# A change to a kernel

A Trainium2 kernel in raw Bass. Each change is traced through the code before it is run; then its result is given, and at the end why.

## The inputs

From the reference program:

~~~python
D_MODEL = 1024
BATCH = 1
SEQ = 512
DEPTH = 2
D_MIX = 2 * D_MODEL
D_CONV = D_MIX // 2
CONV_GROUPS = 16
SHORT_CONV = 3
D_SSM = D_MIX - D_CONV
SSM_HEADDIM = 64
SSM_HEADS = D_SSM // SSM_HEADDIM
SSM_GROUPS = 2
SSM_STATE = 128
SSM_CONV = 4
SSM_CHUNK = 128
D_XBC = D_SSM + 2 * SSM_GROUPS * SSM_STATE
D_IN = 3 * D_CONV + D_SSM + D_XBC + SSM_HEADS
SPLITS = [D_CONV, 2 * D_CONV, 3 * D_CONV, 3 * D_CONV + D_SSM, 3 * D_CONV + D_SSM + D_XBC]
PEER_HEADS = 8
PEER_KEYS = 128
PEER_EXPERTS = PEER_KEYS * PEER_KEYS
PEER_TOPK = 16
PEER_DHALF = 128
PEER_BLOCK = 128
PLE_DIM = 256
EPS = 1e-6
kernel_name = "hymba_conv_ssd_peer_trunk"
_drawn_inputs = setup_inputs
def setup_inputs(seed: int = 0) -> dict:
    key = jax.random.key(seed)
    ks = jax.random.split(key, 24)
    f32 = jnp.float32
    nrm = lambda k, shape, scale: (jax.random.normal(k, shape, f32) * scale).astype(f32)
    gain = lambda k, shape: 1.0 + 0.05 * jax.random.normal(k, shape, f32)
    dt0 = jnp.exp(jax.random.uniform(ks[7], (DEPTH, SSM_HEADS), f32) * (jnp.log(0.1) - jnp.log(0.001)) + jnp.log(0.001))
    return {
        "x": nrm(ks[0], (BATCH, SEQ, D_MODEL), 1.0),
        "p": nrm(ks[1], (DEPTH, BATCH, SEQ, PLE_DIM), 1.0),
        "norm_mix_w": gain(ks[2], (DEPTH, D_MODEL)),
        "w_in": nrm(ks[3], (DEPTH, D_MODEL, D_IN), D_MODEL ** -0.5),
        "conv_w": nrm(ks[4], (DEPTH, SHORT_CONV, D_CONV), SHORT_CONV ** -0.5),
        "mconv_w": nrm(ks[5], (DEPTH, SSM_CONV, D_XBC), SSM_CONV ** -0.5),
        "mconv_b": nrm(ks[6], (DEPTH, D_XBC), 0.01),
        "dt_bias": dt0 + jnp.log(-jnp.expm1(-dt0)),
        "a_log": jnp.log(jax.random.uniform(ks[8], (DEPTH, SSM_HEADS), f32, 1.0, 16.0)),
        "d_skip": gain(ks[9], (DEPTH, SSM_HEADS)),
        "conv_norm_w": gain(ks[10], (DEPTH, D_CONV)),
        "ssd_norm_w": gain(ks[11], (DEPTH, D_SSM)),
        "w_out": nrm(ks[12], (DEPTH, D_MIX, D_MODEL), D_MIX ** -0.5),
        "norm_ffn_w": gain(ks[13], (DEPTH, D_MODEL)),
        "peer_wq": nrm(ks[14], (DEPTH, D_MODEL, PEER_HEADS * 2 * PEER_DHALF), D_MODEL ** -0.5),
        "peer_keys": nrm(ks[15], (DEPTH, PEER_HEADS, 2, PEER_KEYS, PEER_DHALF), PEER_DHALF ** -0.5),
        "peer_u": nrm(ks[16], (DEPTH, PEER_EXPERTS, D_MODEL), D_MODEL ** -0.5),
        "peer_v": nrm(ks[17], (DEPTH, PEER_EXPERTS, D_MODEL), PEER_HEADS ** -0.5),
        "norm_ple_w": gain(ks[18], (DEPTH, D_MODEL)),
        "w_ple_gate": nrm(ks[19], (DEPTH, D_MODEL, D_MODEL), D_MODEL ** -0.5),
        "w_ple": nrm(ks[20], (DEPTH, PLE_DIM, D_MODEL), PLE_DIM ** -0.5),
        "final_norm_w": gain(ks[21], (D_MODEL,)),
    }
def setup_inputs(seed=0):
    import zlib
    import numpy as np
    out = dict(_drawn_inputs(seed))
    spreads = {}
    factors = {'mconv_b': 2.74, 'norm_ple_w': 4.253}
    for name, (base, spread) in spreads.items():
        noise = np.random.default_rng([zlib.crc32(name.encode()), seed]).standard_normal(out[name].shape)
        drawn = base * np.exp(spread * noise) if base else spread * noise
        out[name] = __import__('jax').numpy.asarray(drawn.astype(out[name].dtype))
    for name, factor in factors.items():
        out[name] = (out[name] * factor).astype(out[name].dtype)
    return out
~~~

## The kernel

This version passes the check below. Parts that the changes do not touch are left out, as marked.

~~~python
from contextlib import ExitStack
import concourse.bass as bass
from concourse import mybir
F32 = mybir.dt.float32
I32 = mybir.dt.int32
U32 = mybir.dt.uint32
ALU = mybir.AluOpType
ACT = mybir.ActivationFunctionType
AX = mybir.AxisListType
P = 128
EPS = 1e-6
NEG = -3.0e38
GELU_C = 0.7978845608028654
GELU_A = 0.044715
TOP_STAGES = 12
VEC_PER_ROUND = 399
SCA_PER_ROUND = 8
class Signal:
    def __init__(self, sem, per_turn, early=None, head=0):
        self.sem, self.per_turn, self.head = sem, per_turn, head
        self.early = per_turn if early is None else early
    def at(self, turn, n):
        if isinstance(turn, int):
            return min(turn, 2) * self.early + max(turn - 2, 0) * self.per_turn + n + self.head
        return turn * self.per_turn + (2 * self.early - 2 * self.per_turn + n + self.head)
class Steps:
    def __init__(self, per_round):
        self.n, self.per_round = 0, per_round
    def one(self):
        self.n += 1
        return 1
    def so_far(self, turn):
        if isinstance(turn, int):
            return self.n
        return turn * self.per_round + (self.n - 2 * self.per_round)
def expert_rows():
    out, slot = [], 0
    count = {"u": 0, "vector": 0, "tensor": 0}
    def row(kind, b, k):
        nonlocal slot
        who = "u" if kind == "u" else ("vector" if (k % 4 == 3 if b == 0 else k % 2 == 1) else "tensor")
        count[who] += 1
        out.append((who, b, k, slot, count[who]))
        slot += 1
    lead = 12
    for k in range(P):
        row("u", 0, k)
    out.append(("w1", 0, 0, 0, 0))
    for k in range(2):
        row("u", 1, k)
    out.append(("w2", 0, 0, 0, 0))
    for k in range(2, lead):
        row("u", 1, k)
    for k in range(lead, P):
        row("u", 1, k)
        row("v", 0, k - lead)
    out.append(("w1", 1, 0, 0, 0))
    for k in range(P - lead, P - lead + 2):
        row("v", 0, k)
    out.append(("w2", 1, 0, 0, 0))
    for k in range(P - lead + 2, P):
        row("v", 0, k)
    out.append(("add", 0, 0, 0, 0))
    for k in range(P):
        row("v", 1, k)
    out.append(("add", 1, 0, 0, 0))
    return out, count
def schedule(entries, stages):
    total = sum(w for _, w in stages)
    upto, done = {}, 0.0
    for name, w in stages:
        done += w
        upto[name] = round(entries * done / total)
    return upto
def over(ap, axis, n):
    a = ap.unsqueeze(axis)
    shape = list(a.shape)
    shape[axis] = n
    return a.to_broadcast(shape)
def trunk(nc, x, p, norm_mix_w, w_in, conv_w, mconv_w, mconv_b, dt_bias, a_log, d_skip, conv_norm_w,
          ssd_norm_w, w_out, norm_ffn_w, peer_wq, peer_keys, peer_u, peer_v, norm_ple_w, w_ple_gate,
          w_ple, final_norm_w, out):
    D = x.shape[2]
    SEQ = x.shape[1]
    DEPTH = p.shape[0]
    KT = D // P
    NBLK = SEQ // P
    HB = 2
    HALVES = NBLK // HB
    T = HB * P
    D_IN = w_in.shape[2]
    HEADS = dt_bias.shape[1]
    HD = D // HEADS
    HG = HEADS // 2
    CONV_K, MCONV_K = conv_w.shape[1], mconv_w.shape[1]
    XT = mconv_b.shape[1] // P
    PH, KEYS, EXPERTS = peer_keys.shape[1], peer_keys.shape[3], peer_u.shape[1]
    TOPK = 16
    J = 2 * PH
    assert SEQ == 2 * T and DEPTH == 2
    SLOTS = PH * TOPK
    PLE = p.shape[3]
    PT = PLE // P
    NW = 512
    TPU = NW // P
    IN_COLS = [D, D + NW, 2 * D, 2 * D + NW, 0, NW, 3 * D, 3 * D + NW] + [4 * D + NW * i for i in range(XT // TPU)]
    U_IN = 0
    U_OUT = len(IN_COLS)
    U_Q = U_OUT + 4
    U_PLE = U_Q + 4
    UNITS = U_PLE + 4
    EVEN = U_PLE - U_PLE // 2
    ODD = U_PLE // 2
    R_CONV = 0
    R_MCONV = R_CONV + CONV_K * KT
    R_MB = R_MCONV + MCONV_K * XT
    R_CN = R_MB + XT
    R_SN = R_CN + KT
    ROWS = R_SN + KT
    SMALL = 16 * 9
    RING = 8
    SUMS = 448
    BODY = 2 * RING
    entries, n_rows = expert_rows()
    tensor_rows = [sum(e[0] == "tensor" and e[1] <= b for e in entries) for b in range(HB)]
    vector_rows = [sum(e[0] == "vector" and e[1] <= b for e in entries) for b in range(HB)]
    diag_groups = [(0, 4 * q, 1, 3) for q in range(P // 4)] + [(1, 8 * q, 2, 4) for q in range(P // 8)]
    group_of, group_end, at = {}, [], 0
# ... lines 129 to 133 left out
    embed_stages = [("e_norm.a", 5), ("e_norm.b", 5), ("e_norm.c", 4), ("e0.0", 7), ("e0.1", 7), ("e1", 4), ("e2.0", 7), ("e2.1", 7), ("e3", 4), ("e4", 6)]
    mix_stages = [("norm0.a", 5), ("norm0.b", 5), ("norm0.c", 4), ("dt", 3)] + [(f"in{u}.{m}", 3.6) for u in range(U_OUT) for m in range(TPU)]
    mix_stages += [("cum0", 4), ("cum1", 4)] + [(f"ssd{i}{x}", w) for i in range(4) for x, w in (("a", 6), ("b", 6), ("c", 5))]
    mix_stages += [("post0", 4), ("post1", 4)] + [(f"out{i}.{b}", 7) for i in range(4) for b in range(HB)]
    mix_stages += [("norm1.a", 5), ("norm1.b", 5), ("norm1.c", 4)] + [(f"q{i}.{m}", 3.6) for i in range(4) for m in range(TPU)] + [("keys", 5), ("score", 5)]
    mix_stages += [(f"top{b}.{j}", 5) for b in range(HB) for j in range(TOP_STAGES)] + [("end", 1)]
    UPTO = {"mix": schedule(len(entries), mix_stages), "both": schedule(len(entries), embed_stages + mix_stages),
            "embed": schedule(len(entries), embed_stages + [("end", 300)])}
    with ExitStack() as c:
        def sb(name, shape, dt=F32):
            return c.enter_context(nc.sbuf_tensor(name, shape, dt))
        def ps(name, shape):
            return c.enter_context(nc.psum_tensor(name, shape, F32))
        def sem(name):
            return c.enter_context(nc.semaphore(name))
# ... lines 149 to 151 left out
        xf = sb("xf", [P, HB, D])
# ... lines 153 to 159 left out
        etmp = sb("etmp", [P, TPU, T])
        state = sb("state", [P, HEADS, HD])
        ring = sb("ring", [P, RING, D])
        junk = sb("junk", [P, 2, D])
        CONV_IN = KT * (CONV_K - 1 + T)
        XBC_IN = XT * (MCONV_K - 1 + T)
        arena = sb("arena", [P, 12 * D + CONV_IN + XBC_IN])
        def region(k0, shape):
            n = 1
            for s in shape:
                n *= s
            flat = arena[:, k0 * D:k0 * D + n]
            if len(shape) == 1:
                return flat
            names = "abc"[:len(shape)]
            sizes = {names[i]: shape[i] for i in range(1, len(shape))}
            return flat.rearrange(f"p ({' '.join(names)}) -> p {' '.join(names)}", **sizes)
# ... lines 177 to 188 left out
        xfn = region(12, [HB, D])
# ... lines 190 to 205 left out
        fin = sb("fin", [P, 2, NBLK])
# ... lines 207 to 228 left out
        idx_u = sb("idx_u", [P, HB, SLOTS], I32)
        gsum = sb("gsum", [P, PH])
        gate = sb("gate", [P, HB, SLOTS])
        act = sb("act", [P, HB, SLOTS])
        gl = sb("gl", [P, HB, SLOTS])
        idx_c = sb("idx_c", [P, HB, SLOTS], I32)
        gate_c = sb("gate_c", [P, HB, SLOTS])
# ... lines 236 to 303 left out
        tv_exp = Signal(sem("s_gate_exp"), 2)
        eidx_done = Signal(sem("s_eidx"), 2)
        idx_done = Signal(sem("s_idx"), 2)
        s_row = [sem(f"s_row{r}") for r in range(RING)]
        ROWS_PER_TURN = 2 * T // RING
        handed = Signal(sem("s_handed"), 1)
        used = {"u": Signal(sem("s_u_used"), n_rows["u"]), "vector": Signal(sem("s_v_added"), n_rows["vector"]),
                "tensor": Signal(sem("s_v_multiplied"), n_rows["tensor"])}
        gelu_raw = Signal(sem("s_gelu_raw"), 2)
        gelu_exp = Signal(sem("s_gelu_exp"), 2)
        w_done = Signal(sem("s_weights"), 2)
        diag_done = Signal(sem("s_diag"), len(diag_groups))
        added = Signal(sem("s_block_added"), 2)
        held = sem("s_held")
# ... lines 318 to 321 left out
        turn_end = sem("s_turn_end")
# ... lines 323 to 325 left out
        s_finsq = sem("s_final_sumsq")
        s_out = sem("s_out")
        def turn_barrier(eng, turn):
            eng.drain()
            eng.sem_inc(turn_end, 1)
            eng.wait_ge(turn_end, (turn + 1) * 5)
            eng.sem_inc(held, 1)
        x_v = x.rearrange("o (b p) d -> p (o b) d", p=P)
        out_v = out.rearrange("o (b p) d -> p (o b) d", p=P)
# ... lines 335 to 350 left out
        def _(sp):
            def stream(src, par, turn, pos):
                if pos >= 2:
                    sp.wait_ge(proj.sem, proj.at(turn, pos - 1))
                    sp.sem_inc(held, 1)
                sp.dma_start(wbuf[:, par, 0:src.shape[1], :], src).then_inc(w_in_sem[par].sem, 16)
            def load_gain(row):
                sp.dma_start(gain[:, :], row.to_broadcast([P, D])).then_inc(gains.sem, 16)
            def embed(turn, half, layer, pos0):
                load_gain(norm_ple_w[layer:layer + 1, :])
                sp.dma_start(ptok[:, :, :], p_v[:, bass.ds(half * HB + layer * NBLK, HB), :]).then_inc(p_in.sem, 16)
                for i in range(4):
                    n, g = divmod(i, 2)
                    view, kt = ((wg_v, KT), (wp_v, PT))[g]
                    stream(view[:, layer * kt:(layer + 1) * kt, n * NW:(n + 1) * NW], i % 2, turn, pos0 + i)
            def mix(turn, half, layer, early):
                pos0 = 0 if early else 4
                norms = 0 if early else 1
                def load_unit(u):
                    if u < U_OUT:
                        src = win_v[:, layer * KT:(layer + 1) * KT, IN_COLS[u]:IN_COLS[u] + NW]
                    elif u < U_Q:
                        n, g = divmod(u - U_OUT, 2)
                        src = wout_v[:, (2 * layer + g) * KT:(2 * layer + g + 1) * KT, n * NW:(n + 1) * NW]
                    else:
                        n = u - U_Q
                        src = wq_v[:, layer * KT:(layer + 1) * KT, n * NW:(n + 1) * NW]
                    stream(src, u % 2, turn, pos0 + u)
                if not early:
                    sp.wait_ge(xns.sem, xns.at(turn, 2))
                    sp.sem_inc(held, 1)
                load_gain(norm_mix_w[layer:layer + 1, :])
                load_unit(0)
                for r0, n, view in rows:
                    sp.dma_start(params[r0:r0 + n, :], view[layer * n:(layer + 1) * n, :]).then_inc(small.sem, 16)
                sp.dma_start(wdt[:, :, :], win_v[:, layer * KT:(layer + 1) * KT, D_IN - HEADS:D_IN]).then_inc(small.sem, 16)
                sp.dma_start(dtb[:, :], dt_bias[layer:layer + 1, :].to_broadcast([P, HEADS])).then_inc(small.sem, 16)
                sp.dma_start(alog[:, :], a_log[layer:layer + 1, :].to_broadcast([P, HEADS])).then_inc(small.sem, 16)
                sp.dma_start(dall[:, :], d_skip[layer:layer + 1, :].to_broadcast([P, HEADS])).then_inc(small.sem, 16)
                for u in range(1, U_OUT):
                    load_unit(u)
                sp.wait_ge(xns.sem, xns.at(turn, norms * HB + 2))
                sp.sem_inc(held, 1)
                load_gain(norm_ffn_w[layer:layer + 1, :])
                for u in range(U_OUT, U_Q):
                    load_unit(u)
                sp.wait_ge(out_used.sem, out_used.at(turn, 4))
                sp.sem_inc(held, 1)
                sp.dma_start(keys.rearrange("p q d -> p (q d)"), keys_v[layer * P:(layer + 1) * P, :]).then_inc(keys_in.sem, 16)
                for u in range(U_Q, U_PLE):
                    load_unit(u)
# ... lines 402 to 416 left out
            for b in range(NBLK):
                sp.wait_ge(s_fin, b + 1)
                sp.dma_start(out_v[:, b, :], ring[:, b, :]).then_inc(s_out, 16)
            sp.wait_ge(s_out, 16 * NBLK)
        @block.gpsimd
        def _(g):
            g.memset(ident[:, :], 0.0).then_inc(s_const, 1)
            g.memset(ones[:, :], 1.0).then_inc(s_const, 1)
            g.iota(iota_i[:, :], pattern=[[1, TOPK]], base=0, channel_multiplier=0).then_inc(s_const, 1)
            g.wait_ge(s_const, 3)
            g.affine_select(out=ident[:, :], in_=ident[:, :], compare_op=ALU.not_equal, fill=1.0, base=0,
                            pattern=[[-1, P]], channel_multiplier=1).then_inc(s_const, 1)
            g.affine_select(out=causalT[:, :], in_=ones[:, :], compare_op=ALU.is_ge, fill=0.0, base=0,
                            pattern=[[1, P]], channel_multiplier=-1).then_inc(s_const, 1)
            g.wait_ge(s_const, 5)
            turn_barrier(g, 0)
            with g.Fori(0, 2 * HALVES) as bgt:
                g.wait_ge(handed.sem, handed.at(bgt, 1))
                g.sem_inc(held, 1)
                consumer = {}
                for who, b, k, slot, nth in entries:
                    if who not in used:
                        continue
                    if who == "tensor" and group_of[b, k][1] == 0:
                        q = group_of[b, k][0]
                        _, k0, st, n = diag_groups[q]
                        if q in (0, P // 4):
                            g.wait_ge(w_done.sem, w_done.at(bgt, b + 1))
                        if q >= 2:
                            g.wait_ge(used["tensor"].sem, used["tensor"].at(bgt, group_end[q - 2]))
                        g.sem_inc(held, 1)
                        g.tensor_tensor(diag[:, q % 2, 0:n, :], over(ident[:, :], 1, n),
                                        over(gl[:, b, k0:k0 + st * (n - 1) + 1:st], 2, P), ALU.mult).then_inc(diag_done.sem, 1)
                    if slot >= RING:
                        last, count = consumer[slot - RING]
                        g.wait_ge(used[last].sem, used[last].at(bgt, count))
                        g.sem_inc(held, 1)
                    consumer[slot] = (who, nth)
                    g.indirect_dma_start(
                        out=ring[:, slot % RING, :], out_offset=None, in_=u_rows if who == "u" else v_rows,
                        in_offset=bass.IndirectOffsetOnAxis(ap=idx_c[:, b, k:k + 1], axis=0),
                    ).then_inc(s_row[slot % RING], 16)
                turn_barrier(g, bgt + 1)
        @block.scalar
        def _(s):
            own = Steps(SCA_PER_ROUND)
            def idle(stage):
                pass
            def follow(kind, bgt):
                done = [0]
                def background(stage):
                    for who, b, k, slot, nth in entries[done[0]:UPTO[kind][stage]]:
                        if who == "w1":
                            s.wait_ge(gelu_raw.sem, gelu_raw.at(bgt, b + 1))
                            s.activation(gl[:, b, :], gl[:, b, :], ACT.Exp, scale=-2.0 * GELU_C).then_inc(gelu_exp.sem, 1)
                    done[0] = UPTO[kind][stage]
                return background
            def norm(turn, half, n, name, background):
                for b in range(HB):
                    hb = h[:, bass.ds(half * HB + b, 1), :].rearrange("p o d -> p (o d)")
                    m = s.activation(etmp[:, 0:4, :].rearrange("p a b -> p (a b)"), hb, ACT.Square,
                                     accum_out=ss[:, b:b + 1])
                    if b == HB - 1:
                        m.then_inc(sumsq.sem, 1)
                    else:
                        m.then_inc(s_sca, own.one())
                        s.wait_ge(s_sca, own.so_far(turn))
                        s.sem_inc(held, 1)
                background(name + ".b")
                s.wait_ge(meansq.sem, meansq.at(turn, n + 1))
                s.activation(rstd[:, :], ss[:, :], ACT.Ln).then_inc(s_sca, own.one())
                s.wait_ge(s_sca, own.so_far(turn))
                s.activation(rstd[:, :], rstd[:, :], ACT.Exp, scale=-0.5).then_inc(rstds.sem, 1)
                background(name + ".c")
                for b in range(HB):
                    s.wait_ge(tr_done.sem, tr_done.at(turn, n * HB + b + 1))
                    s.copy(xnT[:, :, b * P:(b + 1) * P],
                           ppf[:, b * D:(b + 1) * D].rearrange("p (a b) -> p a b", b=P)).then_inc(xnT_done.sem, 1)
            def embed(turn, half, n0, pos0, background):
                background("e_norm.a")
                if n0:
                    s.wait_ge(pg_used.sem, pg_used.at(turn, 2 * n0))
                    s.sem_inc(held, 1)
                norm(turn, half, n0, "e_norm", background)
                s.wait_ge(pT_tr.sem, pT_tr.at(turn, n0 + 1))
                s.copy(pT, pxt).then_inc(pT_cp.sem, 1)
                for n in range(2):
                    background(f"e{2 * n}.1")
                    s.wait_ge(proj.sem, proj.at(turn, pos0 + 2 * n + 1))
                    if n:
                        s.wait_ge(pg_used.sem, pg_used.at(turn, 2 * n0 + n))
                    else:
                        s.wait_ge(xnT_done.sem, xnT_done.at(turn, 2 * n0 + 2))
                    s.activation(etmp[:, :, :].rearrange("p a b -> p (a b)"), pp[:, 0].rearrange("p a b -> p (a b)"),
                                 ACT.Exp, scale=-1.0).then_inc(pg_exp.sem, 1)
            def mix(turn, half, early, background):
# ... lines 513 to 599 left out
                for b in range(HB):
# ... lines 601 to 608 left out
                    s.wait_ge(tv_sub.sem, tv_sub.at(turn, b + 1))
                    s.activation(gate[:, b, :], gate[:, b, :], ACT.Exp).then_inc(tv_exp.sem, 1)
                background("end")
            s.wait_ge(s_const, 5)
            s.wait_ge(s_hload, 16)
            mix(0, 0, True, idle)
            turn_barrier(s, 0)
            s.wait_ge(handed.sem, handed.at(0, 1))
            mix(1, 1, True, follow("mix", 0))
            turn_barrier(s, 1)
            before = own.n
            with s.Fori(0, HALVES) as half:
                turn = half + HALVES
                s.wait_ge(handed.sem, handed.at(turn - 1, 1))
                s.sem_inc(held, 1)
                background = follow("both", turn - 1)
                embed(turn, half, 0, 0, background)
# ... lines 626 to 634 left out
            embed(turn, 1, 1, 4, idle)
            s.wait_ge(pg_used.sem, pg_used.at(turn, 4))
            for b in range(NBLK):
                s.activation(junk[:, b % 2, :], h[:, b, :], ACT.Square, accum_out=fin[:, 0, b:b + 1]).then_inc(s_finsq, 1)
                s.wait_ge(s_finsq, b + 1)
            s.wait_ge(s_finsq, NBLK + 1)
            s.activation(fin[:, 1, :], fin[:, 1, :], ACT.Ln).then_inc(s_finsq, 1)
            s.wait_ge(s_finsq, NBLK + 2)
            s.activation(fin[:, 1, :], fin[:, 1, :], ACT.Exp, scale=-0.5).then_inc(s_finsq, 1)
        @block.vector
        def _(v):
            own = Steps(VEC_PER_ROUND)
            def h_of(half, b):
                return h[:, bass.ds(half * HB + b, 1), :].rearrange("p o d -> p (o d)")
            def h_cols(half, b, c0, n):
                return h[:, bass.ds(half * HB + b, 1), c0:c0 + n].rearrange("p o d -> p (o d)")
            def idle(stage):
                pass
            def follow(kind, bgt, bg_half, turn):
                done = [0]
                def row_in(slot):
                    v.wait_ge(s_row[slot % RING], (bgt * ROWS_PER_TURN + (slot // RING + 1)) * 16)
                def background(stage):
                    for who, b, k, slot, nth in entries[done[0]:UPTO[kind][stage]]:
                        if who == "u":
                            row_in(slot)
                            if nth > 2:
                                v.wait_ge(used["u"].sem, used["u"].at(bgt, nth - 2))
                            v.scalar_tensor_tensor(out=junk[:, (nth - 1) % 2, :], in0=ring[:, slot % RING, :], scalar=1.0,
                                                   in1=xf[:, b, :], op0=ALU.mult, op1=ALU.mult,
                                                   accum_out=act[:, b, k:k + 1]).then_inc(used["u"].sem, 1)
                        elif who == "vector":
                            row_in(slot)
                            if nth > 1:
                                v.wait_ge(used["vector"].sem, used["vector"].at(bgt, nth - 1))
                            v.sem_inc(held, 1)
                            v.scalar_tensor_tensor(out=h_of(bg_half, b), in0=ring[:, slot % RING, :],
                                                   scalar=gl[:, b, k:k + 1], in1=h_of(bg_half, b), op0=ALU.mult,
                                                   op1=ALU.add).then_inc(used["vector"].sem, 1)
                        elif who == "w1":
                            v.wait_ge(used["u"].sem, used["u"].at(bgt, (b + 1) * P))
                            v.tensor_tensor(gl[:, b, :], act[:, b, :], act[:, b, :], ALU.mult).then_inc(s_vec, own.one())
                            v.wait_ge(s_vec, own.so_far(turn))
                            v.tensor_scalar(gl[:, b, :], gl[:, b, :], GELU_A, 1.0, ALU.mult, ALU.add).then_inc(s_vec, own.one())
                            v.wait_ge(s_vec, own.so_far(turn))
                            v.tensor_tensor(gl[:, b, :], gl[:, b, :], act[:, b, :], ALU.mult).then_inc(gelu_raw.sem, 1)
                        elif who == "w2":
                            v.wait_ge(gelu_exp.sem, gelu_exp.at(bgt, b + 1))
                            v.tensor_scalar_add(gl[:, b, :], gl[:, b, :], 1.0).then_inc(s_vec, own.one())
                            v.wait_ge(s_vec, own.so_far(turn))
                            v.reciprocal(gl[:, b, :], gl[:, b, :]).then_inc(s_vec, own.one())
                            v.wait_ge(s_vec, own.so_far(turn))
                            v.tensor_tensor(gl[:, b, :], gl[:, b, :], act[:, b, :], ALU.mult).then_inc(s_vec, own.one())
                            v.wait_ge(s_vec, own.so_far(turn))
                            v.tensor_tensor(gl[:, b, :], gl[:, b, :], gate_c[:, b, :], ALU.mult).then_inc(w_done.sem, 1)
                            v.wait_ge(w_done.sem, w_done.at(bgt, b + 1))
                        elif who == "add":
                            v.wait_ge(used["tensor"].sem, used["tensor"].at(bgt, tensor_rows[b]))
                            v.wait_ge(used["vector"].sem, used["vector"].at(bgt, vector_rows[b]))
                            v.sem_inc(held, 1)
                            v.tensor_tensor(h_of(bg_half, b), h_of(bg_half, b), pv[:, :], ALU.add).then_inc(added.sem, 1)
                    done[0] = UPTO[kind][stage]
                return background
            def hand_over(turn):
                v.tensor_copy(xf[:, :, :], xfn)
                v.tensor_copy(gate_c[:, :, :], gate[:, :, :])
                v.tensor_copy(idx_c[:, :, :], idx_u[:, :, :]).then_inc(handed.sem, 1)
                v.wait_ge(handed.sem, handed.at(turn - 1, 1))
                v.sem_inc(held, 1)
            def norm(turn, half, n, out_rows, name, background):
                background(name + ".b")
                v.wait_ge(sumsq.sem, sumsq.at(turn, n + 1))
                v.tensor_scalar(ss[:, :], ss[:, :], 1.0 / D, EPS, ALU.mult, ALU.add).then_inc(meansq.sem, 1)
                v.wait_ge(gains.sem, gains.at(turn, 16 * (n + 1)))
                v.wait_ge(rstds.sem, rstds.at(turn, n + 1))
                for b in range(HB):
                    v.scalar_tensor_tensor(out=out_rows[:, b, :], in0=h_of(half, b), scalar=rstd[:, b:b + 1], in1=gain[:, :],
                                           op0=ALU.mult, op1=ALU.mult).then_inc(xns.sem, 1)
            def silu_tail(turn, out, e, arg, signal):
                v.tensor_scalar_add(e, e, 1.0).then_inc(s_vec, own.one())
                v.wait_ge(s_vec, own.so_far(turn))
                v.reciprocal(e, e).then_inc(s_vec, own.one())
                v.wait_ge(s_vec, own.so_far(turn))
                v.tensor_tensor(out, e, arg, ALU.mult).then_inc(signal.sem, 1)
            def embed(turn, half, n0, pos0, background):
                norm(turn, half, n0, xtmp, "e_norm", background)
                e2 = etmp[:, :, :].rearrange("p a b -> p (a b)")
                for n in range(2):
                    background(f"e{2 * n + 1}")
                    v.wait_ge(pg_exp.sem, pg_exp.at(turn, 2 * n0 + n + 1))
                    v.tensor_scalar_add(e2, e2, 1.0).then_inc(s_vec, own.one())
                    v.wait_ge(s_vec, own.so_far(turn))
                    v.reciprocal(e2, e2).then_inc(s_vec, own.one())
                    v.wait_ge(s_vec, own.so_far(turn))
                    v.wait_ge(proj.sem, proj.at(turn, pos0 + 2 * n + 2))
                    v.tensor_tensor(e2, e2, pp[:, 1].rearrange("p a b -> p (a b)"), ALU.mult).then_inc(s_vec, own.one())
                    v.wait_ge(s_vec, own.so_far(turn))
                    for b in range(HB):
                        hh = h_cols(half, b, n * NW, NW)
                        m = v.tensor_tensor(hh, hh, e2[:, b * NW:(b + 1) * NW], ALU.add)
                    m.then_inc(pg_used.sem, 1)
            def clear():
                v.memset(conv_past[:, :, :], 0.0)
                v.memset(xbc_past[:, :, :], 0.0)
                v.memset(state[:, :, :], 0.0).then_inc(s_vec, own.one())
                v.wait_ge(s_vec, own.n)
            def mix(turn, half, early, background):
# ... lines 742 to 784 left out
                    def tap(j, t):
                        return paramsT[:, R_CONV + j * KT + t:R_CONV + j * KT + t + 1]
# ... lines 787 to 808 left out
                    def mtap(j, t):
                        return paramsT[:, R_MCONV + j * XT + t:R_MCONV + j * XT + t + 1]
# ... lines 811 to 878 left out
                v.wait_ge(s_vec, own.so_far(turn))
                v.tensor_tensor(sums[:, 0:HB], sums[:, 0:HB], sums[:, HB:2 * HB], ALU.add).then_inc(s_vec, own.one())
                v.wait_ge(s_vec, own.so_far(turn))
                v.tensor_scalar(ss2[:, :, 0], sums[:, 0:HB], 1.0 / D, EPS, ALU.mult, ALU.add)
                v.tensor_scalar(ss2[:, :, 1], sums[:, 2 * HB:3 * HB], 1.0 / D, EPS, ALU.mult,
                                ALU.add).then_inc(ss2_ms.sem, 1)
                v.wait_ge(rstd2s.sem, rstd2s.at(turn, 1))
                for i in range(4):
# ... lines 887 to 896 left out
                background("norm1.a")
                norm(turn, half, n0 + 1, xfn, "norm1", background)
                for b in range(HB):
                    background(f"top{b}.0")
                    v.wait_ge(score_cp.sem, score_cp.at(turn, b + 1))
                    v.sem_inc(held, 1)
                    for j in range(J):
                        v.max(out=sv[:, j, 0:8], in_=sc[:, j, :]).then_inc(s_vec, own.one())
# ... lines 905 to 927 left out
                    v.tensor_tensor(cand[:, :, :, :], over(svp[:, :, 0, :], 3, TOPK), over(svp[:, :, 1, :], 2, TOPK),
                                             ALU.add).then_inc(s_vec, own.one())
                    background(f"top{b}.5")
                    v.wait_ge(s_vec, own.so_far(turn))
# ... lines 932 to 965 left out
                    for s_ in range(2):
# ... lines 967 to 971 left out
                        v.wait_ge(s_vec, own.so_far(turn))
                        v.tensor_reduce(out=ei[:, s_, :], in_=hot, axis=AX.X, op=ALU.add).then_inc(s_vec, own.one())
                        v.wait_ge(s_vec, own.so_far(turn))
                    v.scalar_tensor_tensor(out=eidx[:, :], in0=ei[:, 0, :], scalar=float(KEYS), in1=ei[:, 1, :],
                                                    op0=ALU.mult, op1=ALU.add).then_inc(s_vec, own.one())
                    v.wait_ge(s_vec, own.so_far(turn))
                    if not early:
                        v.tensor_scalar_add(eidx[:, :], eidx[:, :], float(EXPERTS)).then_inc(s_vec, own.one())
                        v.wait_ge(s_vec, own.so_far(turn))
                    v.tensor_copy(idx_u[:, b, :], eidx[:, :]).then_inc(idx_done.sem, 1)
                    background(f"top{b}.11")
                    v.wait_ge(tv_exp.sem, tv_exp.at(turn, b + 1))
                    v.tensor_reduce(out=gsum[:, :], in_=gb, axis=AX.X, op=ALU.add).then_inc(s_vec, own.one())
                    v.wait_ge(s_vec, own.so_far(turn))
                    v.reciprocal(gsum[:, :], gsum[:, :]).then_inc(s_vec, own.one())
# ... lines 987 to 991 left out
            v.tensor_copy(iota_f[:, :], iota_i[:, :]).then_inc(s_vec, own.one())
            clear()
            v.wait_ge(s_hload, 16)
            mix(0, 0, True, idle)
            turn_barrier(v, 0)
            hand_over(1)
            mix(1, 1, True, follow("mix", 0, 0, 1))
            clear()
            turn_barrier(v, 1)
            before = own.n
            with v.Fori(0, HALVES) as half:
                turn = half + HALVES
                hand_over(turn)
                background = follow("both", turn - 1, 1 - half, turn)
                embed(turn, half, 0, 0, background)
                mix(turn, half, False, background)
                turn_barrier(v, turn)
            assert own.n - before == VEC_PER_ROUND, f"vec_turn={own.n - before}"
            own.n += VEC_PER_ROUND
            turn = 2 * HALVES
            hand_over(turn)
            background = follow("embed", turn - 1, 1, turn)
            embed(turn, 0, 0, 0, background)
            background("end")
            turn_barrier(v, turn)
            embed(turn, 1, 1, 4, idle)
            v.wait_ge(s_finsq, NBLK)
            v.tensor_scalar(fin[:, 1, :], fin[:, 0, :], 1.0 / D, EPS, ALU.mult, ALU.add).then_inc(s_finsq, 1)
            v.wait_ge(gains.sem, gains.at(turn, 16 * 3))
            v.wait_ge(s_finsq, NBLK + 3)
            for b in range(NBLK):
                v.scalar_tensor_tensor(out=ring[:, b, :], in0=h[:, b, :], scalar=fin[:, 1, b:b + 1], in1=gain[:, :],
                                       op0=ALU.mult, op1=ALU.mult).then_inc(s_fin, 1)
        @block.tensor
        def _(t):
            etf = etmp[:, :, :].rearrange("p a b -> p (a b)")
            def idle(stage):
                pass
            def follow(kind, bgt):
                done = [0]
                def background(stage):
                    for who, b, k, slot, nth in entries[done[0]:UPTO[kind][stage]]:
                        if who != "tensor":
                            continue
                        q, j = group_of[b, k]
                        first = k == 0
                        last = (b == 0 and k == P - 2) or (b == 1 and k == P - 2)
                        if j == 0:
                            t.wait_ge(diag_done.sem, diag_done.at(bgt, q + 1))
                        if first and b:
                            t.wait_ge(added.sem, added.at(bgt, b))
                        t.wait_ge(s_row[slot % RING], (bgt * ROWS_PER_TURN + (slot // RING + 1)) * 16)
                        for n in range(D // NW):
                            mm = t.matmul(pv[:, n * NW:(n + 1) * NW], diag[:, q % 2, j, :],
                                          ring[:, slot % RING, n * NW:(n + 1) * NW], start=first, stop=last)
                        mm.then_inc(used["tensor"].sem, 1)
                    done[0] = UPTO[kind][stage]
                return background
            def block_of(tile, k, b):
                return tile[:, k, b * P:(b + 1) * P]
            def norm_T(turn, n, rows_in, name, background):
                background(name + ".c")
                for b in range(HB):
                    t.wait_ge(xns.sem, xns.at(turn, n * HB + b + 1))
                    for k in range(KT):
                        mm = t.transpose(ppf[:, b * D + k * P:b * D + (k + 1) * P], rows_in[:, b, k * P:(k + 1) * P],
                                         ident[:, :])
                    mm.then_inc(tr_done.sem, 1)
            def embed(turn, n0, pos0, background):
                background("e_norm.a")
                t.wait_ge(p_in.sem, p_in.at(turn, 16 * (n0 + 1)))
                for b in range(HB):
                    for k in range(PT):
                        m_ = b * PT + k
                        mm = t.transpose(px[:, m_ * P:(m_ + 1) * P], ptok[:, b, k * P:(k + 1) * P], ident[:, :])
                mm.then_inc(pT_tr.sem, 1)
                norm_T(turn, n0, xtmp, "e_norm", background)
                for i in range(4):
                    n, g = divmod(i, 2)
                    if g == 0:
                        background(f"e{i}.0")
                        if i == 0:
                            t.wait_ge(xnT_done.sem, xnT_done.at(turn, n0 * HB + HB))
                        else:
                            t.wait_ge(pg_exp.sem, pg_exp.at(turn, 2 * n0 + n))
                    else:
                        background(f"e{i}")
                        if i == 1:
                            t.wait_ge(pT_cp.sem, pT_cp.at(turn, n0 + 1))
                        else:
                            t.wait_ge(pg_used.sem, pg_used.at(turn, 2 * n0 + n))
                    t.wait_ge(w_in_sem[g].sem, w_in_sem[g].at(turn, 16 * (2 * n0 + n + 1)))
                    nk = (KT, PT)[g]
                    for b in range(HB):
                        if g == 0 and b:
                            background(f"e{i}.1")
                        for k in range(nk):
                            lhs = pT[:, b * PT + k, :] if g else block_of(xnT, k, b)
                            mm = t.matmul(pp[:, g, b, :], lhs, wbuf[:, g, k, :], start=(k == 0), stop=(k == nk - 1))
                    mm.then_inc(proj.sem, 1)
            def mix(turn, early, background):
                n0 = 0 if early else 1
                def weights(u):
                    t.wait_ge(w_in_sem[u % 2].sem, w_in_sem[u % 2].at(turn, 16 * (u // 2 + 1 + 2 * n0)))
                def tiles_unit(u, name):
                    weights(u)
                    for m in range(TPU):
                        if m:
                            background(f"{name}.{m}")
                        for k in range(KT):
                            mm = t.matmul(ppt[:, u % 2, m, :], wbuf[:, u % 2, k, m * P:(m + 1) * P], xnT[:, k, :],
                                          start=(k == 0), stop=(k == KT - 1))
                    mm.then_inc(proj.sem, 1)
# ... lines 1105 to 1206 left out
                background("end")
            t.wait_ge(s_const, 5)
            t.sem_inc(proj.sem, 1)
            mix(0, True, idle)
            turn_barrier(t, 0)
            mix(1, True, follow("mix", 0))
            turn_barrier(t, 1)
# ... lines 1214 to 1225 left out
_INS = ['x', 'p', 'norm_mix_w', 'w_in', 'conv_w', 'mconv_w', 'mconv_b', 'dt_bias', 'a_log', 'd_skip', 'conv_norm_w',
        'ssd_norm_w', 'w_out', 'norm_ffn_w', 'peer_wq', 'peer_keys', 'peer_u', 'peer_v', 'norm_ple_w', 'w_ple_gate',
        'w_ple', 'final_norm_w']
def kernel(**inputs):
# ... lines 1230 to 1235 left out
    for name in _INS:
        a = _np.ascontiguousarray(inputs[name])
        arrays[f"in_{name}_dram"] = a
        args.append(nc.dram_tensor(f"in_{name}_dram", a.shape, _mybir.dt.from_np(a.dtype), kind="ExternalInput").ap())
    shape = inputs["x"].shape
    args.append(nc.dram_tensor("out_0_dram", shape, _mybir.dt.float32, kind="ExternalOutput").ap())
# ... lines 1242 to 1245 left out
~~~

## The check

Each version is built for the chip and then run in the instruction-level simulator with its race detector on. The run must end, and the outputs must be finite and agree with the reference within bounds. A version can fail by a data race, a semaphore race, a deadlock, NaN or inf, wrong values, a read of memory that it has not written, or a refusal by the build. The simulator fills memory that was never written with NaN and refuses most reads of bytes that still belong to an earlier tile.

## Change 1, to the kernel above

~~~diff
--- before.py
+++ after.py
@@ -13,6 +13,7 @@
 GELU_C = 0.7978845608028654
 GELU_A = 0.044715
 TOP_STAGES = 12
+LEAD = 96
 VEC_PER_ROUND = 399
 SCA_PER_ROUND = 8
 class Signal:
@@ -65,12 +66,12 @@
         row("v", 1, k)
     out.append(("add", 1, 0, 0, 0))
     return out, count
-def schedule(entries, stages):
+def schedule(first, last, stages):
     total = sum(w for _, w in stages)
-    upto, done = {}, 0.0
+    upto, done = {"start": first}, 0.0
     for name, w in stages:
         done += w
-        upto[name] = round(entries * done / total)
+        upto[name] = first + round((last - first) * done / total)
     return upto
 def over(ap, axis, n):
     a = ap.unsqueeze(axis)
@@ -118,9 +119,8 @@
     R_SN = R_CN + KT
     ROWS = R_SN + KT
     SMALL = 16 * 9
-    RING = 8
+    RING = 10
     SUMS = 448
-    BODY = 2 * RING
     entries, n_rows = expert_rows()
     tensor_rows = [sum(e[0] == "tensor" and e[1] <= b for e in entries) for b in range(HB)]
     vector_rows = [sum(e[0] == "vector" and e[1] <= b for e in entries) for b in range(HB)]
@@ -137,8 +137,13 @@
     mix_stages += [("post0", 4), ("post1", 4)] + [(f"out{i}.{b}", 7) for i in range(4) for b in range(HB)]
     mix_stages += [("norm1.a", 5), ("norm1.b", 5), ("norm1.c", 4)] + [(f"q{i}.{m}", 3.6) for i in range(4) for m in range(TPU)] + [("keys", 5), ("score", 5)]
     mix_stages += [(f"top{b}.{j}", 5) for b in range(HB) for j in range(TOP_STAGES)] + [("end", 1)]
-    UPTO = {"mix": schedule(len(entries), mix_stages), "both": schedule(len(entries), embed_stages + mix_stages),
-            "embed": schedule(len(entries), embed_stages + [("end", 300)])}
+    lead_stages = [(name, w if name.startswith("top1") else 0) for name, w in mix_stages]
+    UPTO = {"lead": schedule(0, LEAD, lead_stages), "mix": schedule(LEAD, len(entries), mix_stages),
+            "both": schedule(0, len(entries), embed_stages + mix_stages),
+            "embed": schedule(0, len(entries), embed_stages + [("end", 300)])}
+    first_done = entries.index(("add", 0, 0, 0, 0)) + 1
+    assert first_done <= UPTO["mix"]["top0.11"] and first_done <= UPTO["both"]["top0.11"]
+    assert LEAD <= P
     with ExitStack() as c:
         def sb(name, shape, dt=F32):
             return c.enter_context(nc.sbuf_tensor(name, shape, dt))
@@ -160,7 +165,6 @@
         etmp = sb("etmp", [P, TPU, T])
         state = sb("state", [P, HEADS, HD])
         ring = sb("ring", [P, RING, D])
-        junk = sb("junk", [P, 2, D])
         CONV_IN = KT * (CONV_K - 1 + T)
         XBC_IN = XT * (MCONV_K - 1 + T)
         arena = sb("arena", [P, 12 * D + CONV_IN + XBC_IN])
@@ -304,11 +308,11 @@
         tv_exp = Signal(sem("s_gate_exp"), 2)
         eidx_done = Signal(sem("s_eidx"), 2)
         idx_done = Signal(sem("s_idx"), 2)
-        s_row = [sem(f"s_row{r}") for r in range(RING)]
-        ROWS_PER_TURN = 2 * T // RING
-        handed = Signal(sem("s_handed"), 1)
-        used = {"u": Signal(sem("s_u_used"), n_rows["u"]), "vector": Signal(sem("s_v_added"), n_rows["vector"]),
-                "tensor": Signal(sem("s_v_multiplied"), n_rows["tensor"])}
+        row_in = [Signal(sem(f"s_row{r}"), 16 * len(range(r, sum(n_rows.values()), RING))) for r in range(RING)]
+        handed = Signal(sem("s_handed"), 2)
+        used = {"u": Signal(sem("s_u_used"), n_rows["u"], head=n_rows["u"]),
+                "vector": Signal(sem("s_v_added"), n_rows["vector"], head=n_rows["vector"]),
+                "tensor": Signal(sem("s_v_multiplied"), n_rows["tensor"], head=n_rows["tensor"])}
         gelu_raw = Signal(sem("s_gelu_raw"), 2)
         gelu_exp = Signal(sem("s_gelu_exp"), 2)
         w_done = Signal(sem("s_weights"), 2)
@@ -328,7 +332,7 @@
         def turn_barrier(eng, turn):
             eng.drain()
             eng.sem_inc(turn_end, 1)
-            eng.wait_ge(turn_end, (turn + 1) * 5)
+            eng.wait_ge(turn_end, (turn + 1) * 4)
             eng.sem_inc(held, 1)
         x_v = x.rearrange("o (b p) d -> p (o b) d", p=P)
         out_v = out.rearrange("o (b p) d -> p (o b) d", p=P)
@@ -429,14 +433,18 @@
             g.affine_select(out=causalT[:, :], in_=ones[:, :], compare_op=ALU.is_ge, fill=0.0, base=0,
                             pattern=[[1, P]], channel_multiplier=-1).then_inc(s_const, 1)
             g.wait_ge(s_const, 5)
-            turn_barrier(g, 0)
+            g.sem_inc(used["u"].sem, n_rows["u"])
+            g.sem_inc(used["vector"].sem, n_rows["vector"])
+            g.sem_inc(used["tensor"].sem, n_rows["tensor"])
+            rows_of = [e for e in entries if e[0] in used]
+            before_turn = {slot % RING: (who, nth) for who, _, _, slot, nth in rows_of}
             with g.Fori(0, 2 * HALVES) as bgt:
                 g.wait_ge(handed.sem, handed.at(bgt, 1))
                 g.sem_inc(held, 1)
-                consumer = {}
-                for who, b, k, slot, nth in entries:
-                    if who not in used:
-                        continue
+                for i, (who, b, k, slot, nth) in enumerate(rows_of):
+                    if who == "u" and b == 1 and k == 0:
+                        g.wait_ge(handed.sem, handed.at(bgt, 2))
+                        g.sem_inc(held, 1)
                     if who == "tensor" and group_of[b, k][1] == 0:
                         q = group_of[b, k][0]
                         _, k0, st, n = diag_groups[q]
@@ -448,22 +456,23 @@
                         g.tensor_tensor(diag[:, q % 2, 0:n, :], over(ident[:, :], 1, n),
                                         over(gl[:, b, k0:k0 + st * (n - 1) + 1:st], 2, P), ALU.mult).then_inc(diag_done.sem, 1)
                     if slot >= RING:
-                        last, count = consumer[slot - RING]
+                        last, _, _, _, count = rows_of[i - RING]
                         g.wait_ge(used[last].sem, used[last].at(bgt, count))
-                        g.sem_inc(held, 1)
-                    consumer[slot] = (who, nth)
+                    else:
+                        last, count = before_turn[slot]
+                        g.wait_ge(used[last].sem, used[last].at(bgt, count - n_rows[last]))
+                    g.sem_inc(held, 1)
                     g.indirect_dma_start(
                         out=ring[:, slot % RING, :], out_offset=None, in_=u_rows if who == "u" else v_rows,
                         in_offset=bass.IndirectOffsetOnAxis(ap=idx_c[:, b, k:k + 1], axis=0),
-                    ).then_inc(s_row[slot % RING], 16)
-                turn_barrier(g, bgt + 1)
+                    ).then_inc(row_in[slot % RING].sem, 16)
         @block.scalar
         def _(s):
             own = Steps(SCA_PER_ROUND)
             def idle(stage):
                 pass
             def follow(kind, bgt):
-                done = [0]
+                done = [UPTO[kind]["start"]]
                 def background(stage):
                     for who, b, k, slot, nth in entries[done[0]:UPTO[kind][stage]]:
                         if who == "w1":
@@ -611,15 +620,15 @@
                 background("end")
             s.wait_ge(s_const, 5)
             s.wait_ge(s_hload, 16)
-            mix(0, 0, True, idle)
+            mix(0, 0, True, follow("lead", 0))
             turn_barrier(s, 0)
-            s.wait_ge(handed.sem, handed.at(0, 1))
+            s.wait_ge(handed.sem, handed.at(0, 2))
             mix(1, 1, True, follow("mix", 0))
             turn_barrier(s, 1)
             before = own.n
             with s.Fori(0, HALVES) as half:
                 turn = half + HALVES
-                s.wait_ge(handed.sem, handed.at(turn - 1, 1))
+                s.wait_ge(handed.sem, handed.at(turn - 1, 2))
                 s.sem_inc(held, 1)
                 background = follow("both", turn - 1)
                 embed(turn, half, 0, 0, background)
@@ -635,7 +644,7 @@
             embed(turn, 1, 1, 4, idle)
             s.wait_ge(pg_used.sem, pg_used.at(turn, 4))
             for b in range(NBLK):
-                s.activation(junk[:, b % 2, :], h[:, b, :], ACT.Square, accum_out=fin[:, 0, b:b + 1]).then_inc(s_finsq, 1)
+                s.activation(xf[:, b % 2, :], h[:, b, :], ACT.Square, accum_out=fin[:, 0, b:b + 1]).then_inc(s_finsq, 1)
                 s.wait_ge(s_finsq, b + 1)
             s.wait_ge(s_finsq, NBLK + 1)
             s.activation(fin[:, 1, :], fin[:, 1, :], ACT.Ln).then_inc(s_finsq, 1)
@@ -651,20 +660,16 @@
             def idle(stage):
                 pass
             def follow(kind, bgt, bg_half, turn):
-                done = [0]
-                def row_in(slot):
-                    v.wait_ge(s_row[slot % RING], (bgt * ROWS_PER_TURN + (slot // RING + 1)) * 16)
+                done = [UPTO[kind]["start"]]
                 def background(stage):
                     for who, b, k, slot, nth in entries[done[0]:UPTO[kind][stage]]:
                         if who == "u":
-                            row_in(slot)
-                            if nth > 2:
-                                v.wait_ge(used["u"].sem, used["u"].at(bgt, nth - 2))
-                            v.scalar_tensor_tensor(out=junk[:, (nth - 1) % 2, :], in0=ring[:, slot % RING, :], scalar=1.0,
+                            v.wait_ge(row_in[slot % RING].sem, row_in[slot % RING].at(bgt, 16 * (slot // RING + 1)))
+                            v.scalar_tensor_tensor(out=ring[:, slot % RING, :], in0=ring[:, slot % RING, :], scalar=1.0,
                                                    in1=xf[:, b, :], op0=ALU.mult, op1=ALU.mult,
                                                    accum_out=act[:, b, k:k + 1]).then_inc(used["u"].sem, 1)
                         elif who == "vector":
-                            row_in(slot)
+                            v.wait_ge(row_in[slot % RING].sem, row_in[slot % RING].at(bgt, 16 * (slot // RING + 1)))
                             if nth > 1:
                                 v.wait_ge(used["vector"].sem, used["vector"].at(bgt, nth - 1))
                             v.sem_inc(held, 1)
@@ -695,11 +700,11 @@
                             v.tensor_tensor(h_of(bg_half, b), h_of(bg_half, b), pv[:, :], ALU.add).then_inc(added.sem, 1)
                     done[0] = UPTO[kind][stage]
                 return background
-            def hand_over(turn):
-                v.tensor_copy(xf[:, :, :], xfn)
-                v.tensor_copy(gate_c[:, :, :], gate[:, :, :])
-                v.tensor_copy(idx_c[:, :, :], idx_u[:, :, :]).then_inc(handed.sem, 1)
-                v.wait_ge(handed.sem, handed.at(turn - 1, 1))
+            def hand_over(bgt, b):
+                v.tensor_copy(xf[:, b, :], xfn[:, b, :])
+                v.tensor_copy(gate_c[:, b, :], gate[:, b, :])
+                v.tensor_copy(idx_c[:, b, :], idx_u[:, b, :]).then_inc(handed.sem, 1)
+                v.wait_ge(handed.sem, handed.at(bgt, b + 1))
                 v.sem_inc(held, 1)
             def norm(turn, half, n, out_rows, name, background):
                 background(name + ".b")
@@ -897,6 +902,8 @@
                 background("norm1.a")
                 norm(turn, half, n0 + 1, xfn, "norm1", background)
                 for b in range(HB):
+                    if b:
+                        hand_over(turn, 0)
                     background(f"top{b}.0")
                     v.wait_ge(score_cp.sem, score_cp.at(turn, b + 1))
                     v.sem_inc(held, 1)
@@ -992,16 +999,16 @@
             v.tensor_copy(iota_f[:, :], iota_i[:, :]).then_inc(s_vec, own.one())
             clear()
             v.wait_ge(s_hload, 16)
-            mix(0, 0, True, idle)
+            mix(0, 0, True, follow("lead", 0, 0, 0))
             turn_barrier(v, 0)
-            hand_over(1)
+            hand_over(0, 1)
             mix(1, 1, True, follow("mix", 0, 0, 1))
             clear()
             turn_barrier(v, 1)
             before = own.n
             with v.Fori(0, HALVES) as half:
                 turn = half + HALVES
-                hand_over(turn)
+                hand_over(turn - 1, 1)
                 background = follow("both", turn - 1, 1 - half, turn)
                 embed(turn, half, 0, 0, background)
                 mix(turn, half, False, background)
@@ -1009,7 +1016,7 @@
             assert own.n - before == VEC_PER_ROUND, f"vec_turn={own.n - before}"
             own.n += VEC_PER_ROUND
             turn = 2 * HALVES
-            hand_over(turn)
+            hand_over(turn - 1, 1)
             background = follow("embed", turn - 1, 1, turn)
             embed(turn, 0, 0, 0, background)
             background("end")
@@ -1028,7 +1035,7 @@
             def idle(stage):
                 pass
             def follow(kind, bgt):
-                done = [0]
+                done = [UPTO[kind]["start"]]
                 def background(stage):
                     for who, b, k, slot, nth in entries[done[0]:UPTO[kind][stage]]:
                         if who != "tensor":
@@ -1040,7 +1047,7 @@
                             t.wait_ge(diag_done.sem, diag_done.at(bgt, q + 1))
                         if first and b:
                             t.wait_ge(added.sem, added.at(bgt, b))
-                        t.wait_ge(s_row[slot % RING], (bgt * ROWS_PER_TURN + (slot // RING + 1)) * 16)
+                        t.wait_ge(row_in[slot % RING].sem, row_in[slot % RING].at(bgt, 16 * (slot // RING + 1)))
                         for n in range(D // NW):
                             mm = t.matmul(pv[:, n * NW:(n + 1) * NW], diag[:, q % 2, j, :],
                                           ring[:, slot % RING, n * NW:(n + 1) * NW], start=first, stop=last)
@@ -1207,7 +1214,7 @@
                 background("end")
             t.wait_ge(s_const, 5)
             t.sem_inc(proj.sem, 1)
-            mix(0, True, idle)
+            mix(0, True, follow("lead", 0))
             turn_barrier(t, 0)
             mix(1, True, follow("mix", 0))
             turn_barrier(t, 1)
~~~

### Trace

1. Hunks in order.
 - `LEAD = 96`; `schedule(first, last, stages)` gains a `"start"` key.
 - `RING` goes from 8 to 10 and `BODY` goes.
 - `UPTO` gains `"lead"`, `"mix"` starts at 96, and two asserts are added.
 - `junk` is dropped.
 - `s_row` becomes `row_in` Signals, `handed` counts 2 per turn, and the three `used` Signals get `head=n_rows`.
 - The barrier target is 4 per turn.
 - GpSimd leaves every barrier, pre-increments `used`, waits on `handed` twice per turn, and takes slots 0 to 9 against the previous turn's last rows.
 - Scalar: lead, `handed.at(.., 2)`, final Square into `xf`.
 - Vector: u rows written in place in `ring`, the `nth - 2` wait gone, `hand_over(bgt, b)` split per block.
 - Tensor: lead and `row_in`.

2. Entry numbers. u block 0 is entries 0 to 127, `w1` 128, `w2` 131, u/v pairs from 142 to 373, `w1` 374, `w2` 377, `add` 388, then 128 v rows and the last add: 518 entries. `first_done` is 389. The mix weights sum to 518 and reach 457 at `top0.11`. For `"mix"`, 96 + 422·457/518 is 468; for `"both"`, 518·513/574 is 463. Both asserts hold, and 96 ≤ 128. The lead has weight only in `top1.*`, so its value is 0 through block 0 and 96 at `end`. It holds u rows only, so Scalar and Tensor do nothing in it.

3. Row semaphores. 512 rows over 10 slots give 52 rows for slots 0 and 1 and 51 for the others, which is `len(range(r, 512, 10))`. Slot 0 at bgt=0 waits 16; slot 510 waits 16·52 = 832; slot 0 at bgt=1 waits 832+16. Can two DMAs share a count in flight? A refill waits for `used` of the row before it, and that consumer waited for the full 16. Closed by `g.wait_ge(used[last].sem, ...)`.

4. `used` heads. n_rows is u 256, vector 32+64 = 96, tensor 96+64 = 160. At bgt=0, slot 0 waits `count - n + n` = count, at most n, which GpSimd's own `sem_inc` has met. At bgt=1 slot 0 follows slot 510, and the wait is n + count, the true finish of that row in bgt 0. Could a consumer increment before the pre-increment? Every consumer waits for a row that GpSimd issues after it. All other uses go through `.at`, so the head is included on both sides, `group_end[q - 2]` too.

5. `handed`. The vector order is (0,0) in `mix(0)`, (0,1) after barrier 0, (1,0) in `mix(1)`, (1,1) at the loop's turn 2, (2,0), then turn 3's (2,1) and (3,0), and (3,1) in turn 4: values 1 to 8. GpSimd waits 2·bgt+1 before block 0 and 2·bgt+2 before the first u row of block 1. Each target matches its copy. The register form gives 2·turn + n as well.

6. Does the early copy of block 0 overwrite live data? `hand_over(turn, 0)` writes `xf[:, 0]`, `gate_c[:, 0]` and `idx_c[:, 0]` while bgt turn-1 is still running. By `top0.11` Vector has passed entry 388. Its `used["tensor"]` and `used["vector"]` waits mean that all block 0 v gathers landed, so their index reads are over. The u reads of `xf[:, 0]` were closed by `w1`'s `used["u"].at(bgt, P)`, and `gate_c[:, 0]` by the `w_done` wait. What remains of that turn is v rows of block 1, reading `idx_c[:, 1]`. No overlap.

7. Are the sources of that copy ready? `xfn[:, 0]` was signalled on `xns`, transposed by Tensor, and lies behind the `score_cp` wait of block 0. `idx_u[:, 0]` is followed by the `gsum` reduction with its `s_vec` wait, and VectorE is strict FIFO. `gate[:, 0]` is normalised in left-out lines after `reciprocal(gsum)`. The Trainium skill's Vector engine page says that a DRAIN alone does not make a same-engine read after write safe, so a wait there matters. It is left out; the `xf` copy of 1024 elements stands between in any case. This stays an open point.

8. Block 1 copy, after the barrier. `xf[:, 1]`, `gate_c[:, 1]` and `idx_c[:, 1]` of the older turn were finished by its last `add` before the drain. Scalar waits `handed.at(turn - 1, 2)`, so a later overwrite of the `xfn` region or `gate` comes after the second copy.

9. GpSimd without barriers. Could it write `diag[:, 0]` of the next turn while Tensor reads the old one? Group 0 waits `w_done.at(bgt, 1)`, which Vector raises only after a barrier that Tensor joined drained. Can `gl` be rewritten while GpSimd reads it? `diag_done`, then the matmul, then `used["tensor"]`, then `add` order the read before Vector's next `w1`. Barrier arithmetic: sp, scalar, vector and tensor give 4 per turn; sp's barrier lines are left out, but the old 5 included GpSimd's one call per turn.

10. Ring in place. Vector reads and writes the same row elementwise with equal patterns; the next gather waits for `used["u"]`, raised on completion. `junk` had the removed `nth - 2` wait for its two halves only; `act` columns are distinct, and `w1` waits for all 128. The final Square writes `xf[:, b % 2]` after Vector's last u reads, with `s_finsq` between uses. `ring` grows by 8 KiB per partition and `junk` frees 8 KiB.

11. Deadlock through the moved stages. In `"mix"`, `w1` 128 now falls in `in1.2` (130) and `w2` 131 in `in1.3` (133); formerly both were in `in7`. Vector blocks at `w2` until Scalar reaches a call covering entry 128. Which stages Vector and Scalar call in the input units is left out. `w1` 374 falls in `q0.3`, and `add` 388 in `q2.0`, inside the q stages as in the unchanged `"both"` table (`q2.0` and `q3.0`). Tensor at `q1.3` already covers 388 entries (index 387), enough for the u rows that `w1` needs. No cycle shows in printed lines.

12. Cross-turn progress. GpSimd may prefetch ten u rows of the next turn during `top1`. They wait in slots freed by old rows, and Vector takes them next turn; nothing old sits behind them in its queue, since all old rows were issued first. In the lead, 96 rows are consumed in `mix(0)` and the rest in `mix(1)` from `"start"` 96, so none is skipped or repeated.

13. Weighing. The counts, heads, slots and hand-over order all close. The riskiest new access is the overwrite of `idx_c[:, 0]` during a running turn, closed by `v.wait_ge(used["tensor"].sem, used["tensor"].at(bgt, tensor_rows[b]))` and the `first_done` assert. The unseen gate tail and the stage calls in the input units remain as smaller risks, a data race and a hang respectively. The forecast is a pass.

Verdict before the run: it passes the check (chance of passing: 72 in 100).

### Result

The version passed the check.

## Why change 1 passed

A near version deadlocked:

~~~text
DeadlockException: Deadlock detected!
simulate(): machine quiescent with 17 timeline(s) still parked — deadlock:
  core 0 I-11350: parked on SemWait { wait: SyncWait { sync_type: semaphore, id: 186, ant_name: Some("s_turn_end"), wait_mode: sem_ge_imm, wait_value: Some(4), wait_reg: None }, receive_overhead_ns: 12 }
  core 0 I-125: parked on SemWait { wait: SyncWait { sync_type: semaphore, id: 186, ant_name: Some("s_turn_end"), wait_mode: sem_ge_imm, wait_value: Some(4), wait_reg: None }, receive_overhead_ns: 0 }
[cut]
~~~

From that version to this one:

~~~diff
--- before.py
+++ after.py
@@ -143,5 +143,5 @@
             "embed": schedule(0, len(entries), embed_stages + [("end", 300)])}
     first_done = entries.index(("add", 0, 0, 0, 0)) + 1
-    assert first_done <= UPTO["mix"]["top1.0"] and first_done <= UPTO["both"]["top1.0"]
+    assert first_done <= UPTO["mix"]["top0.11"] and first_done <= UPTO["both"]["top0.11"]
     assert LEAD <= P
     with ExitStack() as c:
@@ -903,7 +903,7 @@
                 norm(turn, half, n0 + 1, xfn, "norm1", background)
                 for b in range(HB):
-                    background(f"top{b}.0")
                     if b:
                         hand_over(turn, 0)
+                    background(f"top{b}.0")
                     v.wait_ge(score_cp.sem, score_cp.at(turn, b + 1))
                     v.sem_inc(held, 1)
~~~

Vector is both the producer of `handed` and the consumer of the first rows, so order within its own queue decides. In `mix(0)` the lead gives weight only to `top1.*`: twelve stages of weight 5, so `top1.0` already covers round(96·5/60) = 8 u rows. Each waits on `row_in`. GpSimd gathers none before `g.wait_ge(handed.sem, handed.at(bgt, 1))`, target 1 at bgt 0, and only `hand_over(0, 0)` raises it. This version keeps `hand_over(turn, 0)` before `background(f"top{b}.0")`, so the copy comes first.

In the near version Vector reached row 0 before its own hand-over: Vector waited for GpSimd and GpSimd for Vector. The message shows two instructions parked on `s_turn_end` at 4, the target of `turn_barrier` at turn 0. They are likely other engines waiting for Vector; the printed part does not name the Vector–GpSimd pair.

The earlier copy also needs the old block 0 finished one stage sooner. The assert moved to `top0.11` checks that: 389 ≤ 468 and 389 ≤ 463. The rule comes from the code; the message fits it.

On a chip. No chip run of this version is shown, and a pass in the simulator leaves that open.

The trace in hindsight. Steps 5 and 6 carry most of the pass: the `handed` values 1 to 8, and the overwrite of block 0 after entry 388 is passed. The place where the near version broke was not tested: step 5 lists the hand-overs and step 12 says 96 rows are consumed in `mix(0)`, but neither sets `hand_over(turn, 0)` against the 8 rows that `top1.0` takes. Step 11 looked for cycles only in the input and q stages. Steps 7, 9 and 11 rested partly on left-out lines (the gate tail, sp's barrier calls, the input-stage calls); the pass settles these for the simulator only.

To carry over. When background work is moved into an earlier turn, check in the consuming engine's own program order that the signal its producer waits for is raised before the first stage that takes a row.
